# A change to a kernel

A Trainium2 kernel in raw Bass. Each change is traced through the code before it is run; then its result is given, and at the end why.

## The inputs

From the reference program:

~~~python
D_MODEL = 1024
BATCH = 1
SEQ = 128
DEPTH = 1
DEC_BATCH = 1
DEC_SEQ = 1024
PAST_LEN = 128
GRID_W = 64
GLA_HEADS = 4
GLA_KEY = D_MODEL // 2
GLA_VAL = D_MODEL
GLA_DK = GLA_KEY // GLA_HEADS
GLA_DV = GLA_VAL // GLA_HEADS
GATE_RANK = 16
GLA_TAU = 16.0
GLA_CHUNK = 64
S5_WIDTH = D_MODEL
S5_GROUP = 16
S5_GROUPS = S5_WIDTH // S5_GROUP
S5_STATE = 64
S5_CHUNK = 128
LRU_WIDTH = 3 * D_MODEL // 2
LRU_BLOCK = 128
LRU_BLOCKS = LRU_WIDTH // LRU_BLOCK
LRU_CONV = 4
LRU_C = 8.0
MLP_HIDDEN = 4 * D_MODEL
ALPHA = (2.0 * DEPTH) ** 0.25
BETA = (8.0 * DEPTH) ** -0.25
IN_WIDTHS = (GLA_KEY, GLA_KEY, GLA_VAL, GLA_VAL, 2 * GATE_RANK, S5_WIDTH, LRU_WIDTH, LRU_WIDTH, 3 * D_MODEL)
IN_COLS = sum(IN_WIDTHS)
kernel_name = "hybrid_gla_s5_rglru_flow_step"
F32 = jnp.float32
~~~

The reference program's inputs, by name, type and shape:

~~~text
x_prompt: float32 [1, 128, 1024]
x_sample: float32 [1, 1024, 1024]
state_gla: float32 [1, 1, 2, 4, 128, 256]
state_s5_re: float32 [1, 1, 2, 64, 64]
state_s5_im: float32 [1, 1, 2, 64, 64]
state_lru: float32 [1, 1, 2, 1536]
c: float32 [1, 1024]
c_ctx: float32 [1024]
w_ada: float32 [1, 1024, 6144]
b_ada: float32 [1, 6144]
w_in: float32 [1, 1024, 10272]
gla_w_gate: float32 [1, 2, 16, 512]
gla_b_gate: float32 [1, 2, 512]
gla_norm_g: float32 [1, 1024]
s5_lam_re: float32 [1, 2, 64, 64]
s5_lam_im: float32 [1, 2, 64, 64]
s5_log_step: float32 [1, 2, 64]
s5_b_re: float32 [1, 64, 64, 16]
s5_b_im: float32 [1, 64, 64, 16]
s5_c_re: float32 [1, 64, 16, 64]
s5_c_im: float32 [1, 64, 16, 64]
s5_d: float32 [1, 1024]
s5_w_glu: float32 [1, 1024, 1024]
lru_conv_w: float32 [1, 4, 1536]
lru_conv_b: float32 [1, 1536]
lru_w_a: float32 [1, 2, 12, 128, 128]
lru_b_a: float32 [1, 2, 1536]
lru_w_i: float32 [1, 2, 12, 128, 128]
lru_b_i: float32 [1, 2, 1536]
lru_lam: float32 [1, 2, 1536]
w_br_gla: float32 [1, 1024, 1024]
w_br_s5: float32 [1, 1024, 1024]
w_br_lru: float32 [1, 1536, 1024]
w_out: float32 [1, 1024, 1024]
ln1_g: float32 [1, 1024]
ln1_b: float32 [1, 1024]
ln2_g: float32 [1, 1024]
ln2_b: float32 [1, 1024]
w_mlp_in: float32 [1, 1024, 4096]
w_mlp_out: float32 [1, 4096, 1024]
~~~

## The kernel

This version passes the check below. Parts that the changes do not touch are left out, as marked.

~~~python
from contextlib import ExitStack
import numpy as np
import concourse.bass as bass
from concourse import mybir
F32 = mybir.dt.float32
F32R = mybir.dt.float32r
I32 = mybir.dt.int32
ALU = mybir.AluOpType
ACT = mybir.ActivationFunctionType
P = 128
D = 1024
KD = D // P
# ... lines 13 to 38 left out
GROUPS = 64
S5P = 64
S5I = 16
SCH = 8
NCH = T // SCH
NCC = TC // SCH
NCS = TS // SCH
# ... lines 46 to 48 left out
UW = 1024
# ... lines 50 to 75 left out
        self.nc, self.ctx, self.dram = nc, ctx, dram
# ... lines 77 to 87 left out
class Stream:
    def __init__(self, core, ctx, name, raw_width=UW):
# ... lines 90 to 97 left out
        self.split_done = core.sem(f"{name}_split_done")
        self.proj_done = core.sem(f"{name}_proj_done")
        self.bank_free = [core.sem(f"{name}_bank_free{s}") for s in range(2)]
    def prime(self, sync):
        sync.sem_inc(self.split_done, 2)
# ... lines 103 to 105 left out
    def load(self, sync, u, par, src, width=UW):
        sync.wait_ge(self.split_done, u + 1)
        sync.dma_start(self.raw[par][:, 0:width], src).then_inc(self.raw_in[par], 16)
    def split(self, pool, u, par, q, groups_before, width=UW, used=None):
        pool.wait_ge(self.raw_in[par], 16 * q + 16)
        if used is None:
            pool.wait_ge(self.proj_done, groups_before + PROJ0)
        else:
            pool.wait_ge(used[0], used[1])
        w = slice(0, width)
        pool.tensor_tensor(self.hi[par][:, w], self.raw[par][:, w], self.core.zero.to_broadcast([P, width]),
                           ALU.add).then_inc(self.hi_done, 1)
        pool.wait_ge(self.hi_done, u + 1)
        pool.tensor_tensor(self.lo[par][:, w], self.raw[par][:, w], self.hi[par][:, w].bitcast(F32),
                           ALU.subtract).then_inc(self.split_done, 1)
    def split_hi(self, act, u, par, q, used):
        act.wait_ge(self.raw_in[par], 16 * q + 16)
        if used is not None:
            act.wait_ge(used[0], used[1])
        act.activation(self.hi[par][:], self.raw[par], ACT.Copy).then_inc(self.hi_done, 1)
    def split_lo(self, pool, u, par):
        pool.wait_ge(self.hi_done, u + 1)
        pool.tensor_tensor(self.lo[par][:], self.raw[par], self.hi[par][:].bitcast(F32),
                           ALU.subtract).then_inc(self.split_done, 1)
    def project(self, pe, u, par, q, rhi, rlo, set_=None, nk=KD, k0=0, wait_split=True, start=True, stop=True,
                free=None):
        set_ = par if set_ is None else set_
        if wait_split:
            pe.wait_ge(self.split_done, u + 3)
# ... lines 135 to 146 left out
def modulate_and_lru(core, hhi, hlo, mod):
    nc, dram = core.nc, core.dram
    with ExitStack() as ctx:
# ... lines 150 to 155 left out
        S = Stream(core, ctx, "lru")
# ... lines 157 to 186 left out
        it = [sb(f"it{d}", [P, T]) for d in range(2)]
# ... lines 188 to 191 left out
        (params_in, lw_in, lw_hi_done, lw_done, zero_done, z_done, c_done, dve_s, act_s, x_mm, x_free, y_mm,
         y_free, g_mm, g_free, conv_done, xh_done, xl_done, tanh_done, s_done, f_done, b_done, dir_done, y_done,
         y_out, fin_out) = (
            sem(n) for n in (
                "params_in", "lw_in", "lw_hi_done", "lw_done", "zero_done", "z_done", "c_done", "dve_s", "act_s",
                "x_mm", "x_free", "y_mm", "y_free", "g_mm", "g_free", "conv_done", "xh_done", "xl_done",
                "tanh_done", "s_done", "f_done", "b_done", "dir_done", "y_done", "y_out", "fin_out"))
# ... lines 199 to 206 left out
        with nc.Block() as block:
            @block.sync
            def _(sync):
                sync.sem_inc(S.split_done, 2)
# ... lines 211 to 231 left out
                def store_y(i):
                    sync.wait_ge(y_done, i + 1)
                    sync.dma_start(dram["y_lru"][i + 1], y[:]).then_inc(y_out, 16)
# ... lines 235 to 276 left out
                sync.wait_ge(y_out, 16 * LBLK)
            @block.gpsimd
            def _(pool):
# ... lines 280 to 284 left out
                S.split_lo(pool, 0, 0)
                S.split_lo(pool, 1, 1)
                gates_lo(0)
                S.split_lo(pool, 2, 0)
                for i in range(LBLK):
                    if i + 1 < LBLK:
                        S.split_lo(pool, 2 * i + 3, 1)
                    if i + 2 < LBLK:
                        S.split_lo(pool, 2 * i + 4, 0)
# ... lines 294 to 296 left out
            def _(pe):
                def band(u, b, out):
                    cols = slice(b * BW, (b + 1) * BW)
                    if b == 0:
                        pe.wait_ge(S.split_done, u + 3)
# ... lines 302 to 353 left out
            def _(act):
                def unit_hi(u):
                    if u < 2 * LBLK:
                        if u >= 2:
                            act.wait_ge(x_mm if u % 2 == 0 else y_mm, NB * (u // 2))
                        S.split_hi(act, u, u % 2, u // 2, None)
# ... lines 360 to 390 left out
                def sigmoids(i, first, count):
                    for g in range(first, first + count):
# ... lines 393 to 396 left out
                        dst = rt[d] if q % 2 == 0 else it[d]
                        col = (PC_BA if q % 2 == 0 else PC_BI) + d
                        act.wait_ge(g_mm, GN * i + g + 1)
                        act.activation(dst[:, b * BW:(b + 1) * BW], core.bank[5 + g % 3][:, 0:BW], ACT.Sigmoid,
# ... lines 401 to 461 left out
            def _(dve):
# ... lines 463 to 519 left out
                def combine(i):
                    for d, at_t in ((0, TC - 1), (1, 0)):
                        st.mark(dve.tensor_copy(fin[:, d, i:i + 1], ht[d][:, at_t:at_t + 1]))
                    if i:
                        dve.wait_ge(y_out, 16 * i)
# ... lines 525 to 583 left out
def gla(core, hhi, hlo):
    nc, dram = core.nc, core.dram
    with ExitStack() as ctx:
# ... lines 587 to 591 left out
        S = Stream(core, ctx, "gla")
# ... lines 593 to 624 left out
        y_out = [sem(f"y_out{b}") for b in range(NB)]
# ... lines 626 to 724 left out
        with nc.Block() as block:
            @block.sync
            def _(sync):
                sync.sem_inc(S.split_done, 2)
# ... lines 729 to 738 left out
                def store_y(h, j):
# ... lines 740 to 742 left out
                    sync.dma_start(dram["y_gla"][2 * h + 2 + w][:, cols], o[h % 2][:, w, cols]).then_inc(y_out[b], 16)
# ... lines 744 to 776 left out
                for b in range(NB):
                    sync.wait_ge(y_out[b], 32 * HEADS)
# ... lines 779 to 781 left out
            def _(pool):
# ... lines 783 to 787 left out
                for u in range(len(UNITS)):
                    S.split_lo(pool, u, u % 2)
            @block.tensor
            def _(pe):
                def band(n):
                    u, b = divmod(n, NB)
                    if b == 0:
                        pe.wait_ge(S.split_done, u + 3)
# ... lines 796 to 903 left out
            def _(act):
                st = Chain(act, act_s)
                def unit_hi(u):
                    if u < len(UNITS):
                        if u >= 2:
                            act.wait_ge(band_mm, NB * (u - 1))
                        S.split_hi(act, u, u % 2, u // 2, None)
# ... lines 911 to 1033 left out
            def _(dve):
# ... lines 1035 to 1063 left out
                def collect(h, s):
                    d, n = STEPS[s]
                    dve.wait_ge(o_mm, NSTEP * h + s + 1)
                    if d == 0 and n % NB == 0 and h >= 2:
                        dve.wait_ge(y_out[n // NB], 32 * (h - 1))
# ... lines 1069 to 1074 left out
                def advance(h, s):
# ... lines 1076 to 1083 left out
                    for c in range(2):
                        dst = end_state(s, c)
                        if dst is None:
# ... lines 1087 to 1091 left out
                        if src is None:
                            st(dve.tensor_copy(dst[:], update_psum(s, c)))
                        else:
                            st(dve.scalar_tensor_tensor(dst[:], src[:], dec[d][:, 2 * n + half:2 * n + half + 1],
# ... lines 1096 to 1219 left out
G4 = 4
NBT = GROUPS // G4
LAGS = SCH + 1
KW = SCH * S5I
def s5_and_gates(core, hhi, hlo):
    nc, dram = core.nc, core.dram
    with ExitStack() as ctx:
# ... lines 1227 to 1237 left out
        LAST = NBT
        RESET = (NCC, NCS)
        S = Stream(core, ctx, "s5")
        pww = [sb(f"pww{c}", [P, GROUPS, SCH]) for c in "ri"]
# ... lines 1242 to 1251 left out
        up = [g[:].rearrange("p (s c) -> p s c", s=SCH) for g in gate]
        with ExitStack() as early:
# ... lines 1254 to 1268 left out
            tabq = [tmp_sb(f"tabq{n}", [P, 2, 4 * G4, NCH]) for n in range(2)]
            tabt = tmp_sb("tabt", [P, 2, 4 * G4, NCC * 4])
        wt = [sb(f"wt{c}", [P, G4 * P]) for c in "ri"]
        wtmp = sb("wtmp", [P, G4 * P])
        win = sb("win", [P, 2 * G4, P])
        HN = NCH + 2
        def out_weights(s):
            return [sb(f"ca{s}{c}", [P, G4 * LAGS * S5I]) for c in "ri"]
        def input_buffer(s):
            return sb(f"ub{s}", [P, G4, NCH])
        def table_buffer(s):
            return sb(f"tab{s}", [P, 2, G4, NCH])
        ca = [out_weights(0)]
        bblk = [[sb(f"bblk{s}{c}", [P, G4, 2 * S5I]) for c in "ri"] for s in range(2)]
        catmp = sb("catmp", [P, G4 * LAGS * S5I])
        ca += [out_weights(1)]
        rt = [sb(f"rot{n}", [P, G4, NCH]) for n in range(2)]
        coef = sb("coef", [P, G4, NCH])
        sb("s5_pad", [P, 8])
        ub, tab = [input_buffer(0)], [table_buffer(0)]
        hn = [sb(f"hn{s}", [P, 2, G4, HN]) for s in range(2)]
        wias = [sb(f"wia{s}", [P, G4, P]) for s in range(2)]
        ub += [input_buffer(s) for s in (1, 2)]
        tab += [table_buffer(1)]
        yb = [sb(f"yb{s}", [P, G4, NCH]) for s in range(2)]
        kst = [sb(f"kst{s}", [32, G4, KW]) for s in range(2)]
        v = sb("s5v", [P, 2, G4, NCH])
        (lam_in, p_in, act_p, trig, dve_s, pw_done, pq_done, bb_done, lag_mm, lag_done, lag_out, tab_done, tab_in0, tab_in1,
         band_done, band_free, item_done, item_free, w_done, w_free, wt_done, ca_done, pool_s, coef_done, bblk_done,
         scan_done, rot_done, fin_s, hn_done, kd_out, y_out0, y_out1, fin_out, const_done) = (
            sem(n) for n in (
                "lam_in", "p_in", "act_p", "trig", "dve_s", "pw_done", "pq_done", "bb_done", "lag_mm", "lag_done", "lag_out",
                "tab_done", "tab_in0", "tab_in1", "band_done", "band_free", "item_done", "item_free", "w_done", "w_free",
# ... lines 1302 to 1309 left out
        tab_in, y_out = [tab_in0, tab_in1], [y_out0, y_out1]
# ... lines 1311 to 1316 left out
        def v3(ap, a):
            return ap.rearrange("p (g a i) -> p g a i", g=G4, a=a)
# ... lines 1319 to 1326 left out
        T_ITEM, K_ITEM, Y_ITEM = [0], [], []
        count = 2
        for n in range(LAST + 1):
            if n + 1 < NBT:
                T_ITEM.append(count)
                count += 2
            if n < NBT:
                K_ITEM.append(count)
                count += 1
            if n:
                Y_ITEM.append(count)
                count += 2
        with nc.Block() as block:
            @block.sync
            def _(sync):
# ... lines 1342 to 1358 left out
                def load_u(n):
                    sync.wait_ge(u_st[(n // 2) % 2], 16 * (n // 4 + 1))
                    for s in range(SCH):
                        src = dram["u_d"][n * G4 * S5I:(n + 1) * G4 * S5I].rearrange("(g j) s c -> j g s c", j=S5I)[:, :, s, :]
# ... lines 1363 to 1369 left out
                def store_tab(q):
                    sync.wait_ge(tab_done, q + 1)
                    dst = dram["s5_tab"][4 * q:4 * q + 4].rearrange("b p x g c -> p x b (g c)")
                    src = tabq[q % 2][:].rearrange("p x (b g) c -> p x b (g c)", b=4)
                    for x in range(2):
                        sync.dma_start(dst[:, x], src[:, x]).then_inc(tab_out[q % 2], 16)
# ... lines 1376 to 1378 left out
                    load_unit(m)
                    store_u(m - 2)
                load_unit(UNITS_U - 1)
                store_tab(0)
                sync.wait_ge(lag_done, 1)
                sync.dma_start(dram["kd"].rearrange("(b g) j d i -> (g j) b d i", g=P // S5I)[:, :, SCH - 1, :],
                               lag0[:]).then_inc(lag_out, 16)
                store_u(UNITS_U - 3)
                load_unit(UNITS_U)
                store_u(UNITS_U - 2)
                load_unit(UNITS_U + 1)
                store_tab(1)
                load_unit(UNITS_U + 2)
                store_u(UNITS_U - 1)
                load_unit(UNITS_U + 3)
                store_tab(2)
                sync.wait_ge(tab_out[0], 64)
                load_u(0)
                load_tab(0)
                load_unit(UNITS_U + 4)
                store_tab(3)
                sync.wait_ge(tab_out[1], 64)
                sync.wait_ge(lag_out, 16)
                sync.sem_inc(const_done, 1)
                def units_from(n):
                    first = [b for s in range(4) for b in bands(n, s)]
                    return [b // NB + 2 for b in first if b % NB == 0 and b // NB + 2 < UNITS]
                for n in range(LAST + 1):
                    for u in units_from(n):
                        load_unit(u)
                    if n + 1 < NBT:
                        if n >= 2:
                            sync.wait_ge(item_done, Y_ITEM[n - 2] + 1 + 1)
                        load_u(n + 1)
                        if n >= 1:
                            sync.wait_ge(rot_done, n)
                        load_tab(n + 1)
                    if n < NBT:
                        sync.wait_ge(item_free, K_ITEM[n] + 1)
                        kd = dram["kd"][n * G4:(n + 1) * G4].rearrange("g j d i -> j g (d i)")
                        ks = kst[n % 2]
                        sync.dma_start(kd[:, :, SCH * S5I:(2 * SCH - 1) * S5I],
                                       ks[0:S5I, :, 0:(SCH - 1) * S5I]).then_inc(kd_out, 16)
                        sync.dma_start(kd[:, :, 0:(SCH - 1) * S5I],
                                       ks[S5I:2 * S5I, :, S5I:SCH * S5I]).then_inc(kd_out, 16)
# ... lines 1424 to 1430 stand in the diff
                        sync.wait_ge(kd_out, 32 * n + 32)
                        if n >= 2:
                            sync.wait_ge(item_done, Y_ITEM[n - 2] + 1 + 1)
                        for s in range(SCH):
                            d0 = (SCH - 1 - s) * S5I
                            sync.dma_start(wias[n % 2][s * S5I:(s + 1) * S5I], kd[:, :, d0:d0 + P]).then_inc(wia_in[n % 2], 16)
                sync.wait_ge(fin_s, 2 * NBT)
                sync.dma_start(dram["new_s5"], fins[:]).then_inc(fin_out, 16)
                sync.wait_ge(fin_out, 16)
                for s in range(2):
                    sync.wait_ge(y_out[s], 128 * (NBT // 2))
                    sync.wait_ge(gate_out[s], 16 * (UNITS_G // 2))
            @block.gpsimd
            def _(pool):
                st = Chain(pool, pool_s)
                def input_weights(n):
                    gs = slice(n * G4, (n + 1) * G4)
                    if n == 0:
                        pool.wait_ge(tab_done, 1)
                        pool.wait_ge(pq_done, 4)
                    else:
                        pool.wait_ge(item_done, T_ITEM[n - 1] + 1 + 1)
                    w4 = [v3(wt[c][:], SCH) for c in range(2)]
                    x4 = v3(wtmp[:], SCH)
                    wsb = [pww[c][:, gs, :].unsqueeze(3).to_broadcast([P, G4, SCH, S5I]) for c in range(2)]
                    bbb = [bb[c][:, gs, :].unsqueeze(2).to_broadcast([P, G4, SCH, S5I]) for c in range(2)]
                    st.mark(pool.tensor_tensor(w4[0], wsb[0], bbb[0], ALU.mult))
                    st(pool.tensor_tensor(x4, wsb[1], bbb[1], ALU.mult))
                    st(pool.tensor_tensor(w4[0], w4[0], x4, ALU.subtract))
                    st.mark(pool.tensor_tensor(w4[1], wsb[0], bbb[1], ALU.mult))
                    st(pool.tensor_tensor(x4, wsb[1], bbb[0], ALU.mult))
                    st(pool.tensor_tensor(w4[1], w4[1], x4, ALU.add))
                    pool.sem_inc(wt_done, 1)
                def splits(bs):
                    for b in bs:
                        if b % NB == NB - 1 and b // NB + 2 < UNITS:
                            S.split_lo(pool, b // NB + 2, b // NB % 2)
                st(pool.memset(mask[:], 1.0))
                st(pool.memset(mask[:, 0:1], 0.0))
                st(pool.memset(mask[H1, RESET[0]:RESET[0] + 1], 0.0))
                st(pool.memset(mask[H2, RESET[1]:RESET[1] + 1], 0.0))
                for u in range(2):
                    S.split_lo(pool, u, u)
                splits(range(BANDS_U))
                input_weights(0)
                splits(range(BANDS_U, BANDS_U + LEAD))
                for n in range(LAST + 1):
# ... lines 1478 to 1481 left out
                    if n + 2 < NBT:
# ... lines 1483 to 1486 left out
            def _(pe):
                def band(n):
                    u, b = divmod(n, NB)
                    par = u % 2
                    if b == 0:
                        pe.wait_ge(S.split_done, u + 3)
# ... lines 1493 to 1502 left out
                def item(k):
                    if k >= 2:
                        pe.wait_ge(item_free, k - 1)
# ... lines 1506 to 1514 left out
                def inputs(n):
                    pe.wait_ge(item_free, T_ITEM[n] + 1 + 1)
# ... lines 1517 to 1519 left out
                    for g in range(G4):
# ... lines 1521 to 1527 left out
                def lag_blocks(n):
# ... lines 1529 to 1533 left out
                    for g in range(G4):
# ... lines 1535 to 1538 left out
                def outputs(n):
# ... lines 1540 to 1543 left out
                    for x in range(2):
                        bk = item(Y_ITEM[n] + x)
# ... lines 1546 to 1569 left out
                for n in range(LAST + 1):
                    if n < NBT:
# ... lines 1572 to 1574 left out
                    if n + 1 < NBT:
# ... lines 1576 to 1578 left out
                    if n < NBT:
# ... lines 1580 to 1587 left out
            def _(act):
# ... lines 1589 to 1593 left out
                for u in range(2):
                    S.split_hi(act, u, u, 0, (band_done, 3 * u))
# ... lines 1596 to 1598 left out
                def ahead(n):
                    u, b = divmod(n, NB)
                    if b == NB - 1 and u + 2 < UNITS:
                        S.split_hi(act, u + 2, u % 2, u // 2 + 1, (band_done, 3 * (u + 2)))
                def input_powers(c):
                    act.activation(pww[c][H1, :, ::-1], pw[c][H1, 0:SCH, :].rearrange("p l g -> p g l"), ACT.Copy)
                    act.activation(pww[c][H2], pw[c][H2, 0:SCH, :].rearrange("p l g -> p g l"), ACT.Copy).then_inc(pq_done, 1)
                def output_powers(c):
                    act.activation(pq[c][H1], pw[c][H1].rearrange("p l g -> p g l"), ACT.Copy)
                    act.activation(pq[c][H2, :, 0:1], pw[c][H2, 0:1, :].rearrange("p l g -> p g l"), ACT.Copy)
                    act.activation(pq[c][H2, :, SCH:0:-1], pw[c][H2, 1:LAGS, :].rearrange("p l g -> p g l"),
                                   ACT.Copy).then_inc(pq_done, 1)
                def evac_u(n):
# ... lines 1612 to 1615 left out
                    nb = BW // SCH
                    act.activation(up[u % 2][:, :, b * nb:(b + 1) * nb],
                                   core.bank[n % 2][:, 0:BW].rearrange("p (c s) -> p s c", s=SCH),
# ... lines 1619 to 1636 left out
                def evac_t(n):
                    for x in range(2):
                        k = T_ITEM[n] + x
                        act.wait_ge(item_done, k + 1)
                        act.activation(win[:, 4 * x:4 * x + 4, :], core.bank[2 + k % 2][:, :].rearrange("p (a m) -> p a m", a=4),
                                       ACT.Copy).then_inc(item_free, 1)
                def evac_k(n):
# ... lines 1644 to 1649 left out
                    act.activation(kst[n % 2][:], core.bank[2 + k % 2][0:2 * S5I, :].rearrange("p (g a) -> p g a", a=KW),
                                   ACT.Copy).then_inc(item_free, 1)
                def resets(n):
                    gs = slice(n * G4, (n + 1) * G4)
# ... lines 1654 to 1660 left out
                def evac_y(n):
                    if n >= 2:
                        act.wait_ge(y_out[n % 2], 128 * (n // 2))
                    for x in range(2):
                        k = Y_ITEM[n] + x
                        act.wait_ge(item_done, k + 1)
                        act.activation(yb[n % 2][:, 2 * x:2 * x + 2, :],
                                       core.bank[2 + k % 2][:, 0:2 * NCH].rearrange("p (g c) -> p g c", c=NCH),
                                       ACT.Gelu_apprx_tanh).then_inc(item_free, 1)
                def decay(n):
                    if n:
                        act.wait_ge(scan_done, n)
                    for g in range(G4):
                        ins = act.activation(coef[:, g, :], mask[:], ACT.Copy, scale=m8[:, n * G4 + g:n * G4 + g + 1])
                    ins.then_inc(coef_done, 1)
                def b_blocks(n):
                    gs = slice(n * G4, (n + 1) * G4)
                    for c in range(2):
                        act.activation(bblk[n % 2][c][H1, :, 0:S5I], bb[c][H1, gs, :], ACT.Copy)
                        ins = act.activation(bblk[n % 2][c][H2, :, S5I:2 * S5I], bb[c][H2, gs, :], ACT.Copy)
                    ins.then_inc(bblk_done, 1)
                for b in range(BANDS_U):
                    evac_u(b)
                    if b == 6:
                        act.wait_ge(pw_done, 1)
                        act.wait_ge(p_in, 16 * 11)
                    if b in (6, 7):
                        input_powers(b - 6)
                    if b in (9, 10):
                        output_powers(b - 9)
                for b in range(BANDS_U, BANDS_U + LEAD - HELD):
                    evac_gate(b)
                act.wait_ge(tab_done, 1)
                act.wait_ge(pool_s, 4)
                evac_t(0)
                act.wait_ge(blk_clear, 1)
                b_blocks(0)
                for b in range(BANDS_U + LEAD - HELD, BANDS_U + LEAD):
                    evac_gate(b)
                act.wait_ge(tab_done, 4)
                decay(0)
                for n in range(LAST + 1):
                    for b in bands(n, 0):
                        evac_gate(b)
                    if n + 1 < NBT:
                        evac_t(n + 1)
                    for b in bands(n, 1):
                        evac_gate(b)
                    if n:
                        resets(n - 1)
                    if n < NBT:
                        evac_k(n)
                        if n + 1 < NBT:
                            b_blocks(n + 1)
                    for b in bands(n, 2):
                        evac_gate(b)
                    if n + 1 < NBT:
                        decay(n + 1)
                    if n:
# ... lines 1720 to 1725 stand in the diff
                TT, TS_, STT = dve.tensor_tensor, dve.tensor_scalar, dve.scalar_tensor_tensor
                M, A_, SB = ALU.mult, ALU.add, ALU.subtract
                re, im = lam[:, 0, :], lam[:, 1, :]
                s_ = sm
                dve.wait_ge(lam_in, 16 * 6)
                dve.wait_ge(act_p, 1)
                st(TT(s_[1], re, s_[0], M))
                dve.sem_inc(trig, 1)
                ROUND = 1.5 * 2.0 ** 23
                C1, C2 = 6.28125, 0.0019350051879882812
                C3 = 2 * np.pi - C1 - C2
                st(TT(s_[2], im, s_[0], M))
                st(TS_(s_[5], s_[2], 1 / (2 * np.pi), ROUND, M, A_))
                st(TS_(s_[5], s_[5], ROUND, None, SB))
                for cst in (C1, C2, C3):
                    st(STT(s_[2], s_[5], -float(cst), s_[2], M, A_))
                st(TS_(s_[2], s_[2], 3.1415925, -3.1415925, ALU.min, ALU.max))
                dve.sem_inc(trig, 1)
                dve.wait_ge(act_p, 4)
                st(TT(s_[4], s_[4], s_[4], M))
                st(TS_(s_[4], s_[4], -2.0, 1.0, M, A_))
                st.mark(dve.memset(pw[0][:, 0, :], 1.0))
                st.mark(dve.memset(pw[1][:, 0, :], 0.0))
                st.mark(TT(pw[0][:, 1, :], s_[1], s_[4], M))
                st(TT(pw[1][:, 1, :], s_[1], s_[3], M))
                ar, ai = pw[0][:, 1, :], pw[1][:, 1, :]
                st.mark(TT(s_[0], re, re, M))
                st(TT(s_[2], im, im, M))
                st(TT(s_[0], s_[0], s_[2], A_))
                st.mark(dve.reciprocal(s_[0], s_[0]))
                st(TS_(s_[5], ar, 1.0, None, SB))
                st.mark(TT(s_[2], s_[5], re, M))
                st(TT(s_[6], ai, im, M))
                st(TT(s_[2], s_[2], s_[6], A_))
                st(TT(s_[6], s_[2], s_[0], M))
                st.mark(TT(s_[2], ai, re, M))
                st(TT(s_[7], s_[5], im, M))
                st(TT(s_[2], s_[2], s_[7], SB))
                st(TT(s_[7], s_[2], s_[0], M))
                for base, lo, cnt in ((1, 1, 1), (2, 1, 2), (4, 1, 4)):
                    pr = pw[0][:, base:base + 1, :].to_broadcast([P, cnt, GROUPS])
                    pi = pw[1][:, base:base + 1, :].to_broadcast([P, cnt, GROUPS])
                    xr, xi = pw[0][:, lo:lo + cnt, :], pw[1][:, lo:lo + cnt, :]
                    orr, oi = pw[0][:, base + lo:base + lo + cnt, :], pw[1][:, base + lo:base + lo + cnt, :]
# ... lines 1770 to 1794 left out
                def squared(dst, src):
                    st.mark(TT(sq[:], src, src, M))
                    st(STT(dst[:, 1, :], src[:, 0, :], 2.0, src[:, 1, :], M, M))
                    st(TT(dst[:, 0, :], sq[:, 0, :], sq[:, 1, :], SB))
                def unit(dst, src):
# ... lines 1800 to 1802 left out
                    st(TT(dst, src, sq[:, 0:1, :].to_broadcast([P, 2, GROUPS]), M))
# ... lines 1804 to 1841 left out
                for q in range(4):
                    gs = slice(4 * G4 * q, 4 * G4 * (q + 1))
                    NG = 4 * G4
# ... lines 1845 to 1848 left out
                    for k in range(8):
                        n = 2 ** k
                        cnt = min(n, NCH - n)
                        dst = tq[:, :, :, n:n + cnt]
# ... lines 1853 to 1855 left out
                        st.mark(TT(dst, tq[:, :, :, 0:cnt], mc, M))
                        st(TT(x, tq[:, ::-1, :, 0:cnt], ms, M))
                        st(TT(dst, dst, x, A_))
# ... lines 1859 to 1872 left out
                def output_weights(n):
                    gs = slice(n * G4, (n + 1) * G4)
                    if n >= 2:
                        dve.wait_ge(item_done, Y_ITEM[n - 2] + 1 + 1)
                    c4 = [v3(x[:], LAGS) for x in ca[n % 2]]
                    x4 = v3(catmp[:], LAGS)
                    cqb = [pq[c][:, gs, :].unsqueeze(3).to_broadcast([P, G4, LAGS, S5I]) for c in range(2)]
                    ccb = [cc[c][:, gs, :].unsqueeze(2).to_broadcast([P, G4, LAGS, S5I]) for c in range(2)]
# ... lines 1881 to 1887 left out
                def states(n):
                    gs = slice(n * G4, (n + 1) * G4)
# ... lines 1890 to 1910 left out
                    if n >= 2:
                        dve.wait_ge(item_done, Y_ITEM[n - 2] + 1 + 1)
# ... lines 1913 to 1921 left out
                for n in range(NBT):
# ... lines 1923 to 1926 left out
def merge_and_mlp(core, mod, x1):
    nc, dram = core.nc, core.dram
    with ExitStack() as ctx:
# ... lines 1930 to 1941 left out
        S = Stream(core, ctx, "mrg")
# ... lines 1943 to 1962 left out
        y_out = [sem(f"y_out{s}") for s in range(2)]
# ... lines 1964 to 2051 left out
        def turned(tile):
            return tile[:].rearrange("p (t c) -> p c t", t=SCH)
# ... lines 2054 to 2057 left out
        def fill_act(act, n, src=None, slot=None, f=None):
# ... lines 2059 to 2071 left out
            dst = yhi[:, slot, :]
            if len(src.shape) == 3:
                dst = dst.rearrange("p (c t) -> p c t", t=SCH)
            act.activation(dst, src, ACT.Copy).then_inc(hi_f, 1)
        def fill_dve(dve, n, src=None, slot=None, f=None):
# ... lines 2077 to 2081 left out
            if len(src.shape) == 3:
                lo, hi = (x.rearrange("p (c t) -> p c t", t=SCH) for x in (lo, hi))
            dve.tensor_tensor(lo, src, hi, ALU.subtract).then_inc(filled, 1)
        with nc.Block() as block:
            @block.sync
            def _(sync):
                S.prime(sync)
                sync.sem_inc(used, USED0)
                with sync.Fori(0, 4) as i:
# ... lines 2091 to 2105 left out
                for s in range(2):
                    sync.wait_ge(y_out[s], 16 * (KD // 2))
# ... lines 2108 to 2112 left out
                with sync.Fori(1, 4) as i:
# ... lines 2114 to 2119 left out
                for ph, w, src, t0, a0 in ((GLA_, "w_br_gla", "gates", 0, 2 * KD), (S5_, "w_br_s5", "gates", KD, 3 * KD)):
                    with sync.Fori(0, 4) as i:
# ... lines 2122 to 2124 left out
                            load_row(a0 + 2 * i + j, 2 * a0 + 4 * i + 2 * j)
                def load(u):
                    S.load(sync, u, u % 2, source(u))
                def load_x(m):
                    sync.wait_ge(filled, FILL[OUT] + m + 1)
                    sync.dma_start(x1[:, m, :], dram["x_t"][m]).then_inc(x_in[m], 16)
                load(U0)
                load(U0 + 1)
                sync.wait_ge(row_used, 2 * NLATE)
                sync.dma_start(pos_r, dram["pos_r"]).then_inc(pos_in, 16)
                sync.dma_start(pos_c, dram["pos_c"]).then_inc(pos_in, 16)
                for n, name in enumerate(("ln1_g", "ln1_b", "ln2_g", "ln2_b")):
                    sync.dma_start(lnp[:, n, :], dram[name]).then_inc(ln_in, 16)
                load(U0 + 2)
                load_x(4)
                load_x(5)
                load(U0 + 3)
                load_x(0)
                load_x(1)
                load(U0 + 4)
                load_x(2)
                load(U0 + 5)
                load_x(3)
                load_x(6)
                load(U0 + 6)
                load_x(7)
                for u in range(U0 + 7, END):
                    load(u)
                def store_y(b, k0, k1):
                    sync.dma_start(dram["y"].rearrange("k p t -> p k t")[:, k0:k1, band_cols(b)],
                                   x1[:, k0:k1, band_cols(b)]).then_inc(y_stored, 16)
                for b in range(NB):
                    sync.wait_ge(out_done, KD * b + KD // 2)
                    store_y(b, 0, KD // 2)
                    if b < NB - 1:
                        sync.wait_ge(out_done, KD * b + KD)
                        store_y(b, KD // 2, KD)
                sync.wait_ge(out_done, KD * NB - 2)
                store_y(NB - 1, KD // 2, KD - 2)
                sync.wait_ge(last_done, 2)
                store_y(NB - 1, KD - 2, KD)
                sync.wait_ge(y_stored, 32 * NB + 16)
            @block.gpsimd
            def _(pool):
# ... lines 2169 to 2175 stand in the diff
                    for j in range(2):
                        before = USED[LRU] + 24 * i + 12 * j
                        split(UNIT[LRU] + 4 * i + 2 * j, 0, 4 + 2 * i + j, before - 4)
                        split(UNIT[LRU] + 4 * i + 2 * j + 1, 1, 4 + 2 * i + j, before, 4 * P)
                for ph in (GLA_, S5_):
                    with pool.Fori(0, 4) as i:
                        for j in range(2):
                            extra = 4 if ph == GLA_ and j == 0 else 0
                            split(UNIT[ph] + 2 * i + j, j, UNIT[ph] // 2 + i, USED[ph] + 16 * i + 8 * j - 8 + extra)
                pool.wait_ge(row_used, 2 * NLATE)
                pool.memset(ones, 1.0 / D).then_inc(const_done, 1)
                for u in range(U0, END):
                    pool.wait_ge(S.hi_done, u + 1)
                    pool.tensor_tensor(WLO[SLOT[u]], S.raw[u % 2], WHI[SLOT[u]].bitcast(F32),
                                       ALU.subtract).then_inc(S.split_done, 1)
                for n in range(TAIL, len(VISITS)):
                    kind, i, m, b, u = VISITS[n]
                    if m == KD - 1:
                        continue
                    xs, xk = xsum[:, band_cols(b)], x1[:, m, band_cols(b)]
                    pool.wait_ge(dve_free, FREED[n][1])
                    if m == 1:
                        ins = pool.tensor_tensor(xs, x1[:, 0, band_cols(b)], xk, ALU.add)
                    elif m:
                        pool.wait_ge(tail_sum, (KD - 2) * b + m - 1)
                        ins = pool.tensor_tensor(xs, xs, xk, ALU.add)
                    if m:
                        ins.then_inc(tail_sum, 1)
            @block.tensor
            def _(pe):
                def tile_product(ph, i, j):
                    order = ORDER[ph]
                    pe.wait_ge(S.bank_free[j], 12 * ph + 3 * i + 3)
                    for k, slot in enumerate(order):
                        if ph == LRU:
                            u, par, kk = UNIT[ph] + 4 * i + 2 * j + k // 8, k // 8, k % 8
                        else:
                            u, par, kk = UNIT[ph] + 2 * i + j, j, k
                        if kk == 0:
                            pe.wait_ge(S.split_done, u + 3)
                        pe.wait_ge(filled, FILL[ph] + k + 1)
                        for b in range(NB):
                            out = core.bank[3 * j + b][:, 0:BW]
                            cols = slice(b * BW, (b + 1) * BW)
# ... lines 2220 to 2224 left out
                for ph in range(OUT):
                    with pe.Fori(0, 4) as i:
# ... lines 2227 to 2229 left out
                def ready(n):
                    kind, i, x, b, u = VISITS[n]
                    if u not in seen:
                        seen.add(u)
                        pe.wait_ge(S.split_done, u + 3)
# ... lines 2235 to 2258 left out
                            pe.wait_ge(alo_done, EVAC[i, HG - 1, b])
                        products(n, range(HG), 0, HG - 1, HG * (x % 2), yhi[:, KD:], ylo[:, KD:])
                    else:
                        products(n, range(KD), 0, KD - 1, 0, yhi, ylo)
                def mean(q, b):
                    pe.wait_ge(xs_done, q + 1)
                    pe.matmul(core.bank[6][:, 0:BW], ones, xsum[:, band_cols(b)], start=True, stop=True).then_inc(mean_mm, 1)
                def variance(q):
                    pe.wait_ge(qs_done, q + 1)
                    pe.matmul(core.bank[7][:, 0:BW], ones, qs, start=True, stop=True).then_inc(var_mm, 1)
                pe.wait_ge(const_done, 2)
                ready(0)
                products(0, range(KD - 1), 0, KD - 1, 0, yhi, ylo)
                ready(1)
                products(1, range(KD - 1), 0, KD - 1, 0, yhi, ylo)
                products(0, [KD - 1], 0, KD - 1, 0, yhi, ylo)
                products(1, [KD - 1], 0, KD - 1, 0, yhi, ylo)
                for n in range(2, NB * KD):
                    visit(n)
                    if n >= KD and n % KD == 0:
                        mean(n // KD - 1, n // KD - 1)
                    if n >= KD and n % KD == 3:
                        variance(n // KD - 1)
                first = NB * KD
                for n in range(first, len(VISITS) - NB * KD):
                    visit(n)
                    if n == first:
                        mean(2, 2)
                    if n == first + 3:
                        variance(2)
                for n in range(len(VISITS) - NB * KD, len(VISITS)):
                    visit(n)
                    kind, i, m, b, u = VISITS[n]
                    if b and m == 1:
                        mean(NB + b - 1, b - 1)
                    if b and m == 7:
                        variance(NB + b - 1)
                mean(2 * NB - 1, NB - 1)
                variance(2 * NB - 1)
            @block.scalar
            def _(act):
                def issue_s5(k):
                    act.dma_start(yin[k % 4][:], dram["y_d"][k * P:(k + 1) * P].rearrange("p t c -> p (t c)")).then_inc(yin_in[k % 4], 16)
                for k in range(4):
# ... lines 2303 to 2308 stand in the diff
                        issue_s5(k + 2)
                    act.wait_ge(yin_in[k % 4], 16 * (k // 4 + 1))
                    fill_act(act, None, turned(yin[k % 4]), k, k)
                act.wait_ge(crow_in, 16)
                act.activation(crow, crow, ACT.Silu).then_inc(crow_silu, 1)
                for n in range(4):
                    act.wait_ge(filled, n + 5)
                    issue(act, n)
                for m in range(KD):
                    if m < 2:
                        act.wait_ge(filled, KD)
                    else:
                        act.wait_ge(y_out[m % 2], 16 * (m // 2))
                    act.wait_ge(used, USED0 + USED[GLU] + 8 * (m + 1))
                    for b in range(NB):
                        act.activation(gt[m % 2][:, b * BW:(b + 1) * BW], core.bank[3 * (m % 2) + b][:, 0:BW],
                                       ACT.Sigmoid).then_inc(S.bank_free[m % 2], 1)
                    if m < 4:
                        fill_act(act, m)
                    if m == 4:
                        act.wait_ge(filled, KD + 4)
                        issue(act, 7)
                    if m == KD - 1:
                        for n in range(4, 9):
                            fill_act(act, n)
                    act.wait_ge(glu_done, m + 1)
                    act.dma_start(dram["y_s5"][m], gt[m % 2][:]).then_inc(y_out[m % 2], 16)
                for n in range(9, 12):
                    fill_act(act, n)
                for n in range(12, 28):
                    fill_act(act, n)
                def unit_hi(u):
                    act.wait_ge(S.raw_in[u % 2], 16 * (u // 2) + 16)
                    if u < U0 + 6:
                        act.wait_ge(used, USED0 + USED[OUT] - (8 if u == U0 else 0))
                    else:
                        before = [w for w in range(U0, u) if SLOT[w] == SLOT[u]]
                        done = LAST_USE[before[-1]] if before else AT["in", NHG - 1, HG - 1, NB - 1]
                        act.wait_ge(vis_mm, done + 1)
                    act.activation(WHI[SLOT[u]], S.raw[u % 2], ACT.Copy).then_inc(S.hi_done, 1)
                def units_after(n):
                    for u in sorted(HI_AFTER):
                        if HI_AFTER[u] == n:
                            unit_hi(u)
                def mix(n):
# ... lines 2354 to 2423 left out
                    mix(n)
                    b, x = divmod(n, KD)
                    if b == 2 and x == 0:
                        high(0, (6, 7))
                    if b and x == 0:
                        square(b - 1, b - 1)
                    if b and x == 3:
                        rstd(b - 1)
                    if b and x >= 5:
                        high(b - 1, (2 * x - 10, 2 * x - 9))
                first = NB * KD
                for n in range(first, AT["out", 0, 0, 0]):
                    evac_in(n)
                    if n == first:
                        high(1, (6, 7))
                        square(2, 2)
                    if n == first + 3:
                        rstd(2)
                        for k in range(KD):
                            high(2, (k,))
                    if first + 5 <= n < first + 5 + NB:
                        for k in range(KD):
                            residual(n - first - 5, k)
                for n in range(AT["out", 0, 0, 0], len(VISITS)):
                    kind, i, x, b, u = VISITS[n]
                    if kind == "in":
                        evac_in(n)
                        continue
                    units_after(n)
                    if i == NHG - 1 and b:
                        if b == 2 and x < 2:
                            for k in range(4 * x, 4 * x + 4):
                                final(0, k)
                        if x == 1:
                            square(NB + b - 1, b - 1)
                        if x == 7:
                            rstd(NB + b - 1)
                square(2 * NB - 1, NB - 1)
                for k in range(2):
                    final(1, k)
                rstd(2 * NB - 1)
                for k in range(2, KD):
                    final(1, k)
                for k in range(KD - 2):
                    final(NB - 1, k)
# ... lines 2469 to 2474 stand in the diff
                for m in range(KD):
                    if m == KD - 1:
                        for n in range(4, 8):
                            fill_dve(dve, n)
                    dve.wait_ge(S.bank_free[m % 2], 3 * (m // 2) + 6)
                    gm = gt[m % 2][:]
                    tmp = x1[:, m % 2, :]
                    st(dve.tensor_tensor(tmp, yhi[:, m, :].bitcast(F32), ylo[:, m, :].bitcast(F32), ALU.add))
                    dve.tensor_tensor(gm, gm, tmp, ALU.mult).then_inc(glu_done, 1)
                    dve.wait_ge(glu_done, m + 1)
                    if m < 4:
                        fill_dve(dve, m)
                for n in range(8, 12):
                    fill_dve(dve, n)
                def dots(a):
                    if a == 0:
                        dve.wait_ge(crow_silu, 1)
                    dve.wait_ge(row_in, 16 * a + 16)
                    for c in range(2):
                        dve.scalar_tensor_tensor(junk, wrow, 1.0, crow[:, c * D:(c + 1) * D], ALU.mult, ALU.mult,
                                                 accum_out=dot[:, a, c:c + 1]).then_inc(row_used, 1)
                        dve.wait_ge(row_used, 2 * a + c + 1)
                def modulation():
                    dve.wait_ge(bada_in, 16)
                    st(dve.tensor_tensor(mod[:, NMOD1:6 * KD, :], dot[:], bada[:].unsqueeze(2).to_broadcast([P, NLATE, 2]), ALU.add))
                    st(dve.tensor_scalar(mod[:, 4 * KD:5 * KD, :], mod[:, 4 * KD:5 * KD, :], 1.0, None, ALU.add))
                def norm_vectors():
                    dve.wait_ge(ln_in, 64)
                    st.mark(dve.tensor_scalar(ga, lnp[:, 0, :], ALPHA, None, ALU.mult))
                    st.mark(dve.tensor_scalar(ba, lnp[:, 1, :], ALPHA, None, ALU.mult))
                    st.mark(dve.tensor_tensor(gmod, mod[:, 4 * KD:5 * KD, :], lnp[:, 0, :].unsqueeze(2).to_broadcast([P, KD, 2]), ALU.mult))
                    st(dve.tensor_tensor(bmod, mod[:, 4 * KD:5 * KD, :], lnp[:, 1, :].unsqueeze(2).to_broadcast([P, KD, 2]), ALU.mult))
                    st(dve.tensor_tensor(bmod, bmod, mod[:, 3 * KD:4 * KD, :], ALU.add))
                    dve.sem_inc(ln_made, 1)
                def gated(ph, m):
                    k = len(ORDER[ph])
                    par = m % 2
                    dve.wait_ge(used, USED0 + USED[ph] + k * (m + 1))
                    dve.wait_ge(gt_in[par], 16 * (4 * (ph - 1) + m // 2 + 1))
                    for b in range(NB):
                        cols = slice(b * BW, (b + 1) * BW)
                        bk, dst, g = core.bank[3 * par + b][:, 0:BW], x1[:, m, cols], gt[par][:, cols]
                        if ph == LRU:
                            ins = dve.tensor_tensor(dst, bk, g, ALU.mult)
                            ins.then_inc(S.bank_free[par], 1)
                        else:
                            st(dve.tensor_tensor(g, bk, g, ALU.mult))
                            dve.tensor_tensor(dst, dst, g, ALU.add).then_inc(S.bank_free[par], 1)
# ... lines 2523 to 2689 left out
def build(nc, dram):
    with ExitStack() as ctx:
# ... lines 2692 to 2699 left out
        x1 = ctx.enter_context(nc.sbuf_tensor("x1", [P, KD, T], F32))
# ... lines 2701 to 2786 left out
SCRATCH = {"gates": (3 * KD, P, T), "y_lru": (LBLK + 1, P, T), "y_gla": (KD + 2, P, T), "y_s5": (KD, P, T),
           "u_d": (D, SCH, NCH), "y_d": (D, SCH, NCH),
           "s5_tab": (NBT, P, 2, G4, NCH), "kd": (GROUPS, S5I, 2 * SCH - 1, S5I)}
# ... lines 2790 to 2794 left out
    arrays, dram = {}, {}
    for name, a in layout(inputs).items():
        arrays[f"in_{name}"] = a
        dram[name] = nc.dram_tensor(f"in_{name}", a.shape, mybir.dt.from_np(a.dtype), kind="ExternalInput").ap()
    for name, shape in SCRATCH.items():
        dram[name] = nc.dram_tensor(f"mid_{name}", shape, F32, kind="Internal").ap()
    for name, shape in OUTPUTS.items():
        dram[name] = nc.dram_tensor(f"out_{name}", shape, F32, kind="ExternalOutput").ap()
# ... lines 2803 to 2809 left out
~~~

## The check

Each version is built for the chip and then run in the instruction-level simulator with its race detector on. The run must end, and the outputs must be finite and agree with the reference within bounds. A version can fail by a data race, a semaphore race, a deadlock, NaN or inf, wrong values, a read of memory that it has not written, or a refusal by the build. The simulator fills memory that was never written with NaN and refuses most reads of bytes that still belong to an earlier tile.

## Change 1, to the kernel above

~~~diff
--- before.py
+++ after.py
@@ -1424,7 +1424,7 @@
                     if n:
                         sync.wait_ge(item_free, Y_ITEM[n - 1] + 1 + 1)
                         m = n - 1
-                        for t in range(SCH):
+                        for t in range(SCH if m < NBT - 1 else SCH // 2):
                             dst = dram["y_d"][m * G4 * S5I:(m + 1) * G4 * S5I].rearrange("(g i) t c -> i g t c", i=S5I)[:, :, t, :]
                             sync.dma_start(dst, yb[m % 2][t * S5I:(t + 1) * S5I]).then_inc(y_out[m % 2], 16)
                     if n < NBT:
@@ -1720,6 +1720,11 @@
                         evac_y(n - 1)
                     for b in bands(n, 3):
                         evac_gate(b)
+                m = NBT - 1
+                act.wait_ge(item_free, Y_ITEM[m] + 1 + 1)
+                for t in range(SCH // 2, SCH):
+                    dst = dram["y_d"][m * G4 * S5I:(m + 1) * G4 * S5I].rearrange("(g i) t c -> i g t c", i=S5I)[:, :, t, :]
+                    act.dma_start(dst, yb[m % 2][t * S5I:(t + 1) * S5I]).then_inc(y_out[m % 2], 16)
             @block.vector
             def _(dve):
                 st = Chain(dve, dve_s)
@@ -2169,7 +2174,9 @@
                 pool.memset(eps[:], LN_EPS).then_inc(const_done, 1)
                 def split(u, par, q, used_at, width=UW):
                     S.split(pool, u, par, q, None, width, (used, used_at + USED0))
-                with pool.Fori(0, 4) as i:
+                pool.wait_ge(S.split_done, 3)
+                split(1, 1, 0, 0)
+                with pool.Fori(1, 4) as i:
                     for j in range(2):
                         split(2 * i + j, j, i, 16 * i + 8 * j - 8)
                 with pool.Fori(0, 4) as i:
@@ -2303,6 +2310,7 @@
                     issue_s5(k)
                 act.dma_start(crow, dram["crow"].rearrange("c d -> (c d)").partition_broadcast(P)).then_inc(crow_in, 16)
                 act.dma_start(bada[:], dram["bada"][:, NMOD1:6 * KD]).then_inc(bada_in, 16)
+                S.split_hi(act, 0, 0, 0, None)
                 for k in range(KD):
                     if k >= 2 and k + 2 < KD:
                         act.wait_ge(filled, k - 1)
@@ -2469,6 +2477,7 @@
             @block.vector
             def _(dve):
                 st = Chain(dve, dve_s)
+                S.split_lo(dve, 0, 0)
                 for k in range(KD):
                     dve.wait_ge(yin_in[k % 4], 16 * (k // 4 + 1))
                     fill_dve(dve, None, turned(yin[k % 4]), k, k)
~~~

### Trace

1. Inventory, in diff order.
 - Hunk 1 (s5, sync): for m = NBT-1 only, the `y_d` stores cover t 0..3 instead of 0..7. Touches `yb[1]`, `y_out1`.
 - Hunk 2 (s5, scalar): after the n loop, a wait on `item_free` and four `act.dma_start` stores for t 4..7 from `yb[1]`, incrementing `y_out1`.
 - Hunk 3 (merge, gpsimd): unit 0 leaves the loop. A wait `split_done` >= 3 and `split(1, 1, 0, 0)` are inserted, and the loop becomes `Fori(1, 4)`.
 - Hunk 4 (merge, scalar): `S.split_hi(act, 0, 0, 0, None)` comes before the first fills. Touches `raw[0]`, `hi[0]`, `hi_done`.
 - Hunk 5 (merge, vector): `S.split_lo(dve, 0, 0)` is placed first. Touches `raw[0]`, `hi[0]`, `lo[0]`, `split_done`.

2. Hunk 1 values. NBT = 64 // 4 = 16 and SCH = 8. For m = 0..14 the range is still 8, so each adds 8 x 16 = 128 to `y_out[m % 2]`. For m = 15, at n = 16 = LAST, sync stores t 0..3 and adds 64 to `y_out1`. Hunk 2 stores t 4..7 and adds 64. Together `y_out1` reaches 8 x 128 = 1024, which is the final `sync.wait_ge(y_out[s], 128 * (NBT // 2))`. The two t ranges are disjoint, so `y_d` gets every element once.

3. Can a wait on `y_out1` be met by a mixture of the two queues? The act waits are in `evac_y(n)`: for n = 15 it is 128 * 7 = 896, made of m = 1, 3, ..., 13, which only sync issues. The m = 15 increments of both queues come after `item_free` counts that `evac_y(15)` itself produces, so after that wait. The only later wait is 1024, the sum of everything. The Trainium skill's DMA page warns that an intermediate count does not say which transfer landed; here no intermediate count is used after the queues mix.

4. Is `yb[1]` complete when act issues its stores? The wait is `item_free` >= `Y_ITEM[15] + 2`. Counting the item list: T items take 2 x 16 = 32, K 16, Y 32, total 80; `Y_ITEM[15]` = 78, so the wait is 80. The visible increments on `item_free` come from `evac_t`, `evac_k` and `evac_y`, all on act, in the order T(n+1), K(n), Y(n-1), which is the numbering order. At n = 16 `evac_y(15)` produces the last two, before the added wait on the same queue. The wait can therefore be met, and it needs both halves of `yb[1]` to have completed. A program-order assumption is not needed.

5. Does the block end early, or does anything overwrite `yb[1]` while act's DMA reads it? No `evac_y` follows 15. Sync holds the block until 1024, which includes act's 64, so reuse of the SBUF space and the read of `y_d` in `issue_s5` come after. A DMA issued from ACT is an HWDGE copy and the merge block already issues such copies; source and destination views are those of the sync store.

6. Hunks 3 to 5, the counts. Sync primes `split_done` to 2. Load of unit 0 waits for 1 and unit 1 for 2. Act waits `raw_in[0]` >= 16, writes `hi[0]`, `hi_done` becomes 1. DVE waits `hi_done` >= 1, computes `lo[0]`, `split_done` becomes 3. Pool waits 3, then in `S.split` for unit 1 waits `raw_in[1]` >= 16 and `used` >= USED0 + 0. The old loop gave 16*0 + 8*1 - 8 = 0, the same. Pool's add makes `hi_done` 2, its wait is u + 1 = 2, and the subtract makes `split_done` 4.
 First loop trip i = 1, j = 0: unit 2, q 1, `hi_done` 3, used_at 8. Last, i = 3, j = 1: unit 7, q 3, used_at 48. These are the old values for units 2 to 7.

7. Could pool's increment of `hi_done` satisfy DVE's wait for 1, or pool's of `split_done` overtake DVE's? Pool touches neither until `pool.wait_ge(S.split_done, 3)` passes. Value 3 needs sync's 2 and DVE's 1, so it follows DVE's wait and act's increment. Each value has one maker. Without that line, unit 1 could have raised `split_done` to 3 for unit 0; the line closes it.

8. Dropped waits of unit 0. The old split waited `used` >= USED0 - 8; `split_hi` gets `None`. The visible source is `sync.sem_inc(used, USED0)`, and products that would raise it cannot occur before unit 0. For phase 0, `hi[0]` and `lo[0]` have no earlier reader. DVE does not wait on `raw_in[0]` itself, but `hi_done` follows act's wait on it. `raw[0]` is reloaded for unit 2 only at `split_done` >= 3, which follows DVE's read and, through `hi_done`, act's read. Reuse of `hi[0]` by unit 2 on pool waits `used` >= USED0 + 8.

9. Does PE see unit 0 complete? `pe.wait_ge(S.split_done, u + 3)` is 3 for unit 0: DVE's increment, with `hi[0]` behind it. For unit 1 it is 4, pool's.

10. Deadlock? Act now blocks on `raw_in[0]` before any fill, and DVE blocks on act. Sync's path to the first load shows `S.prime` and the `used` increment; the loop body from 2091 is left out. The printed `load` waits only on `split_done`, already 2. Act's DMAs for `yin`, `crow` and `bada` are issued before its new wait. Pool waits on DVE, DVE on act, act on sync: a chain without a return edge in the printed lines.

11. Operands. `split_hi` writes `hi[par][:]` from `raw[par]`, full width; `Stream(core, ctx, "mrg")` uses the default width, as does "lru", where these methods run. `S.raw[u % 2]` is passed bare elsewhere in the merge block. DVE reads raw and hi of matching [P, UW] tiles, and no PSUM operand appears. hi + lo reconstructs raw whichever engine rounds hi, so values stay within the same scheme. `sync.Fori(1, 4)` shows that start 1 is accepted.

12. Later units. From U0 on, pool waits `hi_done` >= u + 1; one increment per unit is preserved, so these counts hold.

13. Weighing. No fault was found. The riskiest access is the shared unit-0 split over three engines, closed by `pool.wait_ge(S.split_done, 3)`; next is act's read of `yb[1]`, closed by the wait at 80. The remaining doubt lies in omitted lines such as sync's first loop body. The forecast is that the version passes.

Verdict before the run: it passes the check (chance of passing: 88 in 100).

### Result

The version passed the check. It also gave the right result on a Trainium2 chip.

## Why change 1 passed

A near version failed with a semaphore race:

~~~text
SemaphoreRace: Pool (I-16556) increments semaphore 102:stage4_mrg_hi_done from 1 to 2 and is not ordered after DVE (I-24691)'s wait for it >= 1, which can be met by Activation (I-23411) (incremented it to 1) and also by this update: on hardware the wait may pass after either.
~~~

From that version to this one:

~~~diff
--- before.py
+++ after.py
@@ -2175,4 +2175,5 @@
                 def split(u, par, q, used_at, width=UW):
                     S.split(pool, u, par, q, None, width, (used, used_at + USED0))
+                pool.wait_ge(S.split_done, 3)
                 split(1, 1, 0, 0)
                 with pool.Fori(1, 4) as i:
~~~

The riskiest point is unit 0's split, now spread over two engines while gpsimd still splits unit 1 on the same counters. Act's `split_hi` raises `hi_done` to 1, DVE's `split_lo` waits `hi_done` >= 1 and raises `split_done` from the primed 2 to 3, and pool's `split(1, 1, 0, 0)` raises `hi_done` again.

`pool.wait_ge(S.split_done, 3)` keeps this right. Value 3 needs sync's 2 plus DVE's increment, which follows DVE's wait and so act's increment. Pool's first update then comes after both and takes `hi_done` from 1 to 2 with its consumer already past.

The near version differs only by that line. Its message names Pool's increment of `stage4_mrg_hi_done` from 1 to 2, not ordered after DVE's wait >= 1, which either increment could meet. Nothing there tied pool to DVE's wait or to act's increment: `raw_in[1]` and `used` do not. On such a pass DVE could read `hi[0]` before act had written it (not run).

The rule comes from the message: a wait must not be one that can also be met by a later increment ordered neither after the wait nor after the increments it counted. In the kernel before the change one queue, gpsimd, ran both splits of each of these early units of the merge stage in turn, with `pool.wait_ge(self.hi_done, u + 1)` between them.

The trace in hindsight. The forecast was right. Step 7 decided it: it asked whether pool's `hi_done` increment could satisfy DVE's wait for 1 and closed the question with the added wait at 3. The near run shows that danger was real. Step 6's counts recompute: `hi_done` 1 then 2, `split_done` 3 then 4, the last used_at 48. Step 4's 80 and step 2's 1024 also hold. Step 13's "three engines" is a slip, since unit 0 is split by act and DVE alone, and gpsimd waits for them and splits unit 1. Step 10 rested in part on the left-out body of sync's first loop; the pass settles that unit 0's load arrives and the chain does not hang. It also settles that the DVE and act operands are accepted.

To carry over. When one unit of a counted stream moves to other engines while the old engine keeps the next unit, check that the old engine's first increment of the shared semaphore is ordered after the new consumer's wait, for example through the count that consumer raises, or after the increments that wait counts.
